# A change to a kernel

A Trainium2 kernel in Tile for eight cores. Each change is traced through the code before it is run; then its result is given, and at the end why.

## The inputs

From the reference program:

~~~python
D_MODEL = 1024
BATCH = 1
SEQ = 1024
DEPTH = 1
SSM_GROUP = 16
SSM_WIDTH = D_MODEL // 2
SSM_GROUPS = SSM_WIDTH // SSM_GROUP
SSM_STATE = 64
CONV_WIDTH = D_MODEL
CONV_K = 3
D_FF = 4 * D_MODEL
NORM_EPS = 1e-6
DT_MIN = 1e-3
DT_MAX = 1e-1
SPLIT_SIZES = (SSM_WIDTH, CONV_WIDTH, CONV_WIDTH, CONV_WIDTH, D_MODEL, D_MODEL)
IN_COLS = sum(SPLIT_SIZES)
SPLIT_POINTS = tuple(int(v) for v in np.cumsum(SPLIT_SIZES)[:-1])
kernel_name = "hybrid_s5_shortconv_gated_block"
~~~

The reference program's inputs, by name, type and shape, before any split over the cores:

~~~text
x: bfloat16 [1, 1024, 1024]
norm_mix_g: bfloat16 [1, 1024]
w_in: bfloat16 [1, 1024, 5632]
b_in: bfloat16 [1, 5632]
lam_re: bfloat16 [1, 32, 64]
lam_im: bfloat16 [1, 32, 64]
log_dt: bfloat16 [1, 32]
ssm_b_re: bfloat16 [1, 32, 64, 16]
ssm_b_im: bfloat16 [1, 32, 64, 16]
ssm_c_re: bfloat16 [1, 32, 16, 64]
ssm_c_im: bfloat16 [1, 32, 16, 64]
ssm_d: bfloat16 [1, 512]
w_glu_a: bfloat16 [1, 512, 1024]
w_glu_b: bfloat16 [1, 512, 1024]
conv_w: bfloat16 [1, 3, 1024]
conv_b: bfloat16 [1, 1024]
w_conv_out: bfloat16 [1, 1024, 1024]
w_out: bfloat16 [1, 1024, 1024]
norm_mlp_g: bfloat16 [1, 1024]
w_ff1: bfloat16 [1, 1024, 4096]
w_ff2: bfloat16 [1, 4096, 1024]
norm_final_g: bfloat16 [1024]
~~~

## The kernel

This version passes the check below. Parts that the changes do not touch are left out, as marked.

~~~python
import contextlib
import concourse.bass as bass
import concourse.tile as tile
from concourse import mybir
from concourse.libnrt import (
    PhysicalAddress,
    get_dma_mask_from_physical,
    logical_to_physical_core_id,
)
from concourse.masks import make_identity
BF = mybir.dt.bfloat16
F32 = mybir.dt.float32
AF = mybir.ActivationFunctionType
OP = mybir.AluOpType
POOL = mybir.EngineType.Pool
ORDERED = {mybir.EngineType.SP, mybir.EngineType.PE, mybir.EngineType.Activation, mybir.EngineType.DVE, POOL}
EPS = 1e-6
MAGIC = 12582912.0
TWO_PI = 6.283185307179586
KEEP = {
    "x_own", "cols", "g_fin", "w_ga", "w_gb", "w_co", "w_o", "w_f1", "x_tl", "pairs", "z_mine", "z_all",
    "c_mine", "c_all", "g_mine0", "g_mine1", "g_all0", "g_all1", "xg", "ident", "sqrt_eps", "colt",
}
def input_shard_spec():
    every = ("core_a", "core_b", "hbm")
    return {
        "lam_re": (None, every, None),
        "lam_im": (None, every, None),
        "log_dt": (None, every),
        "ssm_b_re": (None, every, None, None),
        "ssm_b_im": (None, every, None, None),
        "ssm_c_re": (None, every, None, None),
        "ssm_c_im": (None, every, None, None),
        "ssm_d": (None, every),
        "conv_w": (None, None, every),
        "conv_b": (None, every),
        "w_ff1": (None, None, "hbm"),
        "w_ff2": (None, "hbm", None),
    }
def _peer(arm, rank):
    lg = arm.logical - arm.logical % 8 + rank
    phys = logical_to_physical_core_id(lg, arm.node_id_4, trn_type="TRN2")
    pa = PhysicalAddress.from_phys(phys)
    return pa, get_dma_mask_from_physical(arm.pa.phys, phys)
def kernel(tc: tile.TileContext, ins: dict, outs: list) -> None:
    nc = tc.nc
    out = outs[0]
    v, s, g, te, sy = nc.vector, nc.scalar, nc.gpsimd, nc.tensor, nc.sync
    pid = sy.partition_id()
    pid_g = g.partition_id()
    with (
        tc.tile_pool(name="sb", bufs=1) as sb,
        tc.tile_pool(name="ps", bufs=1, space=bass.MemoryType.PSUM) as pp,
        contextlib.ExitStack() as early_stack,
    ):
        early = early_stack.enter_context(tc.tile_pool(name="early", bufs=1))
        def T(name, shape, dt=BF):
            return (sb if name in KEEP else early).tile(shape, dt, name=name)
        def PS(tag, shape, dt, bufs):
            return pp.tile(shape, dt, name=tag, tag=tag, bufs=bufs)
        fl = lambda t: t[:].rearrange("p a b c -> p (a b c)")
        f3 = lambda t: t.rearrange("p a b -> p (a b)")
        small = lambda name: T(name, [128, 4], F32)
        w_in = T("w_in", [128, 8, 704])
        rows = T("rows", [16, 128])
        rowt = T("rowt", [21, 128])
        u_bias = T("u_bias", [128, 64])
        ldt = T("ldt", [128, 4])
        cnat = T("cnat", [64, 2, 2, 64])
        ynat = T("ynat", [128, 2, 4, 16])
        x_own = T("x_own", [128, 1, 1024])
        x_tl = T("x_tl", [128, 4, 256])
        g_fin = T("g_fin", [128, 256])
        w_ga = T("w_ga", [128, 4, 1024])
        w_gb = T("w_gb", [128, 4, 1024])
        w_co = T("w_co", [128, 8, 1024])
        w_o = T("w_o", [128, 8, 1024])
        w_f1 = T("w_f1", [128, 8, 2048])
        z_mine = T("z_mine", [128, 4, 128])
        z_all = T("z_all", [128, 4, 128])
        c_mine = T("c_mine", [128, 8, 128])
        c_all = T("c_all", [128, 8, 128])
        g_mine = [T("g_mine%d" % i, [128, 8, 128]) for i in range(2)]
        g_all = [T("g_all%d" % i, [128, 8, 128]) for i in range(2)]
        cols = T("cols", [128, 16], F32)
        colt = T("colt", [128, 21], F32)
        g_mix = lambda k: cols[:, k : k + 1]
        lam_re, lam_im = cols[:, 8:12], cols[:, 12:16]
        tcol = lambda i: colt[:, i : i + 1]
        xT_own = [T("xT_own%d" % i, [128, 2, 128]) for i in range(4)]
        xT = [T("xT%d" % i, [128, 8, 2, 128]) for i in range(4)]
        xg = T("xg", [128, 8, 128])
        diag = T("diag", [128, 128])
        ssq = T("ssq", [128, 2], F32)
        rstd = T("rstd", [128, 1], F32)
        warm = T("warm", [128, 512])
        ident = T("ident", [128, 128])
        pw_exp = T("pw_exp", [128, 4], F32)
        preload = T("preload", [128, 1], F32)
        pairs = T("pairs", [128, 128], F32)
        sqrt_eps = T("sqrt_eps", [128, 1], F32)
        V0, V1, V2, V3, V4, V5, V6, V7, NK = 0, 9, 18, 26, 34, 42, 50, 51, 52
        kv = T("kv", [128, NK], F32)
# ... lines 104 to 107 left out
        zwin = T("zwin", [128, 4, 240])
        vbuf = T("vbuf", [128, 10, 128])
        skip = T("skip", [128, 4, 128])
        W2PI = 6.28317
        order = contextlib.ExitStack()
        order.enter_context(tc.manual_schedule(engines=ORDERED))
        xsrc = ins["x"][0].rearrange("(c t) d -> c t d", t=8)
        wsrc = ins["w_in"][0].rearrange("(k p) f -> p k f", p=128)
        def load_lam(e, i, nm):
            e.dma_start(
                out=rows[8 + 4 * i : 12 + 4 * i, :].rearrange("g (h n) -> g h n", h=2),
                in_=ins[nm][0].unsqueeze(1).to_broadcast([4, 2, 64]),
            )
        load_lam(s, 0, "lam_re")
        load_lam(s, 1, "lam_im")
        s.dma_start(out=rows[0:8, :], in_=ins["norm_mix_g"][0].rearrange("(k p) -> k p", p=128))
        s.dma_start(out=ldt[:], in_=ins["log_dt"][0].partition_broadcast(128))
        sy.dma_start(out=x_own[:], in_=xsrc[:, bass.ds(pid, 1), :])
        def load_w(i, base):
            sy.dma_start(
                out=w_in[:, :, 64 + 128 * i : 192 + 128 * i],
                in_=wsrc[:, :, bass.ds(pid * 128 + base, 128)],
            )
        sy.dma_start(out=w_in[:, :, 0:64], in_=wsrc[:, :, bass.ds(pid * 64, 64)])
        load_w(1, 1536)
        load_w(2, 2560)
        for i, cn in enumerate(("ssm_c_re", "ssm_c_im")):
            sy.dma_start(
                out=cnat[:, i, :, :],
                in_=ins[cn][0].rearrange("g c n -> (g c) n").unsqueeze(1).to_broadcast([64, 2, 64]),
            )
        def load_b(e, i, bn):
            for h in range(2):
                e.dma_start(out=ynat[64 * h : 64 * h + 64, i, :, :], in_=ins[bn][0].rearrange("g n c -> n g c"))
        load_b(sy, 0, "ssm_b_re")
        sy.dma_start(out=rowt[0:8, :], in_=ins["norm_mlp_g"][0].rearrange("(k p) -> k p", p=128))
        sy.dma_start(out=rowt[13:16, :], in_=ins["conv_w"][0])
        sy.dma_start(out=rowt[16:17, :], in_=ins["conv_b"][:, :])
        def load_rowt():
            g.dma_start(
                out=rowt[17:21, :].rearrange("g (t a) -> g t a", t=8),
                in_=ins["ssm_d"][0].rearrange("(g a) -> g a", a=16).unsqueeze(1).to_broadcast([4, 8, 16]),
            )
            g.dma_start(out=u_bias[:], in_=ins["b_in"][0, bass.ds(pid_g * 64, 64)].partition_broadcast(128))
        def load_rowt2():
            g.dma_start(
                out=rowt[11:13, :],
                in_=ins["b_in"][0, 3584:5632].rearrange("(r i p) -> i r p", i=2, p=128)[:, bass.ds(pid_g, 1), :],
            )
            g.dma_start(
                out=rowt[8:11, :],
                in_=ins["b_in"][0, 512:3584].rearrange("(i r p) -> i r p", i=3, p=128)[:, bass.ds(pid_g, 1), :],
            )
        def load_tail():
            for n in range(4):
                a = slice(256 * n, 256 * n + 256)
                g.dma_start(
                    out=x_tl[32 * n : 32 * n + 32, :, :],
                    in_=xsrc[:, bass.ds(pid_g, 1), a].rearrange("(b q) o d -> q b (o d)", b=4),
                )
                g.dma_start(out=g_fin[32 * n : 32 * n + 32, :], in_=ins["norm_final_g"][a].partition_broadcast(32))
        def touch(t):
            g.memset(t, 0.0)
        def load_late_w_in():
            touch(w_in[0:1, 0, 64:65])
            load_w(0, 512)
            sy.dma_start(out=w_in[:, :, 448:704], in_=wsrc[:, :, bass.ds(pid * 256 + 3584, 256)])
        def load_glu():
            for dst, name in ((w_gb, "w_glu_b"), (w_ga, "w_glu_a")):
                src = ins[name][0].rearrange("(r g a) d -> g r a d", r=8, g=4)
                for gi in range(4):
                    sy.dma_start(out=dst[:, gi, :], in_=src[gi])
        def load_k8(dst, name, gate):
            src = ins[name][0].rearrange("(k p) d -> p k d", p=128)
            for k in range(8):
                if gate:
                    touch(dst[0:1, k, 0:1])
                sy.dma_start(out=dst[:, k, :], in_=src[:, k, :])
        f1src = ins["w_ff1"][0].rearrange("(k p) f -> p k f", p=128)
        def load_f1(n, gate):
            for i in range(n[0], n[1]):
                h, k = divmod(i, 8)
                a = slice(1024 * h, 1024 * h + 1024)
                if gate:
                    g.memset(w_f1[0:1, k, a.start : a.start + 1], 0.0)
                sy.dma_start(out=w_f1[:, k, a], in_=f1src[:, k, a])
        def xTh(half, k):
            return xT[k % 4][:, 4 * half : 4 * half + 4, k // 4, :]
        def project(half, col):
            ps = PS("mm", [128, 512], F32, 5)
            for k in range(8):
                te.matmul(ps[:], w_in[:, k, col : col + 128], xTh(half, k), start=k == 0, stop=k == 7)
            return ps
        p4 = lambda ps: ps[:].rearrange("p (t c) -> p t c", t=4)
        def gate(ps, half, i):
            s.activation(g_mine[i][:, 4 * half : 4 * half + 4, :], p4(ps), AF.Sigmoid, bias=tcol(11 + i))
        cg = T("cg", [128, 8, 128])
        cb_ = T("cbg", [128, 8, 128])
        halves = [slice(0, 4), slice(4, 8)]
        def conv_gate(half, ps):
            s.activation(cg[:, halves[half], :], p4(ps), AF.Identity, bias=tcol(9))
        def conv_value(half, ps):
            v.scalar_tensor_tensor(out=vbuf[:, 2 + 4 * half : 6 + 4 * half, :], in0=p4(ps), scalar=tcol(10), in1=cg[:, halves[half], :], op0=OP.add, op1=OP.mult)
        def conv_out_gate(half):
            ps = project(half, 64)
            s.activation(cb_[:, halves[half], :], p4(ps), AF.Identity, bias=tcol(8))
        dt_t, lrdt, theta, turns = small("dt_t"), small("lrdt"), small("theta"), small("turns")
# ... lines 215 to 218 left out
        ex = T("ex", [128, 4, NK], F32)
# ... lines 220 to 232 left out
        C1, C2 = 6.28125, 0.0019350051879882812
        C3 = TWO_PI - C1 - C2
        pair_of = lambda t: t.unsqueeze(2).to_broadcast([128, 4, 2])
        per_col = lambda t: t[:].unsqueeze(2).to_broadcast([128, 4, NK])
        per_group = lambda t: t[:].unsqueeze(1).to_broadcast([128, 4, NK])
        def ts(o, i, a, op0, b=None, op1=None):
            if op1 is None:
                v.tensor_scalar(out=o, in0=i, scalar1=a, scalar2=None, op0=op0)
            else:
                v.tensor_scalar(out=o, in0=i, scalar1=a, scalar2=b, op0=op0, op1=op1)
        def reduce_angle(c):
            v.scalar_tensor_tensor(out=theta[:], in0=turns[:], scalar=-c, in1=theta[:], op0=OP.mult, op1=OP.add)
        def rot_fraction(i):
            v.scalar_tensor_tensor(out=rot[:, i], in0=rot[:, i], scalar=-MAGIC, in1=base[:], op0=OP.add, op1=OP.subtract)
        def rot_sine(i):
            s.activation(rot[:, i], rot[:, i], AF.Sin, scale=-W2PI, bias=rb[:, i : i + 1])
        def cmul(e, out_t, n, x1, x2, v1, v2, tag):
            t1 = early.tile([128, 4, n, 16], F32, name=tag + "1", tag=tag + "1", bufs=1)
            t2 = early.tile([128, 4, n, 16], F32, name=tag + "2", tag=tag + "2", bufs=1)
            for tt, xx, vi in ((t1, x1, v1), (t2, x2, v2)):
                a = xx.unsqueeze(2).to_broadcast([128, 4, n, 16])
                b = pwr[:, :, vi : vi + n].unsqueeze(3).to_broadcast([128, 4, n, 16])
                e.tensor_tensor(out=tt[:], in0=a, in1=b, op=OP.mult)
            e.tensor_tensor(out=fl(out_t), in0=fl(t1), in1=fl(t2), op=OP.add)
        def warm_up(n):
            for _ in range(n):
                te.matmul(psw_[:], warm[:, 0:128], warm[:], start=True, stop=True)
        with tc.collective(
            replica_groups=[list(range(8))],
            shared_outs=[t[:] for t in xT] + [z_all[:], c_all[:], g_all[0][:], g_all[1][:]],
            sems=8,
        ) as cc:
            s_x = cc.sems[0:4]
            s_z, s_c, s_g = cc.sems[4], cc.sems[5], cc.sems[6:8]
            v.memset(warm[:], 0.0)
            v.memset(pw_exp[:], -0.5)
            make_identity(nc, ident[:])
            iota = lambda o, pat, base: g.iota(o, pattern=pat, base=base, channel_multiplier=0, allow_small_or_imprecise_dtypes=True)
            iota(kv[:, 0:18].rearrange("p (a b) -> p a b", a=2), [[0, 2], [1, 9]], 0)
            iota(kv[:, 18:34].rearrange("p (a b) -> p a b", a=2), [[0, 2], [1, 8]], 1)
            iota(kv[:, 34:50].rearrange("p (a b) -> p a b", a=2), [[0, 2], [-1, 8]], 7)
# ... lines 274 to 287 left out
            psw_ = PS("mm", [128, 512], F32, 5)
            warm_up(6)
            s.activation(preload[:], pw_exp[:, 0:1], AF.Exp)
            ts(pairs[:, 0:32], ident[:, 0:32], 1.0, OP.mult)
            for n in range(1, 4):
                v.tensor_tensor(out=pairs[:, 0:32], in0=pairs[:, 0:32], in1=ident[:, 32 * n : 32 * n + 32], op=OP.add)
            for n in range(1, 4):
                v.tensor_copy(pairs[:, 32 * n : 32 * n + 32], pairs[:, 0:32])
            load_b(g, 1, "ssm_b_im")
            load_rowt()
            psr = PS("tp", [128, 16], BF, 3)
            te.transpose(psr[:], rows[:], ident[0:16, 0:16])
            v.tensor_copy(cols[:], psr[:])
            warm_up(1)
            xo = x_own[:, 0, :]
            s.activation(cg[:, 0:4].rearrange("p t c -> p (t c)"), xo[:, 512:1024], AF.Square, scale=1.0 / 32, accum_out=ssq[:, 1:2])
            v.scalar_tensor_tensor(
                out=cb_[:, 0:4].rearrange("p t c -> p (t c)"),
                in0=xo[:, 0:512],
                scalar=1.0 / 1024,
                in1=xo[:, 0:512],
                op0=OP.mult,
                op1=OP.mult,
                accum_out=ssq[:, 0:1],
            )
            s.activation(dt_t[:], ldt[:], AF.Exp)
            v.scalar_tensor_tensor(out=rstd[:], in0=ssq[:, 0:1], scalar=EPS, in1=ssq[:, 1:2], op0=OP.add, op1=OP.add)
            g.tensor_tensor(out=rstd[:], in0=rstd[:], in1=pw_exp[:, 0:1], op=OP.pow)
            load_rowt2()
            v.tensor_tensor(out=theta[:], in0=lam_im, in1=dt_t[:], op=OP.mult)
            v.tensor_tensor(out=lrdt[:], in0=lam_re, in1=dt_t[:], op=OP.mult)
            pxg = [PS("mm", [128, 4, 128], BF, 5) for _ in range(2)]
            for k in range(8):
                te.transpose(pxg[k // 4][:, k % 4, :], xo[:, 128 * k : 128 * k + 128], ident[:])
            for b in range(2):
                s.activation(xg[:, 4 * b : 4 * b + 4, :], pxg[b][:], AF.Copy)
            warm_up(1)
            ts(turns[:], theta[:], 1.0 / TWO_PI, OP.mult, MAGIC, OP.add)
            v.tensor_tensor(out=ex[:], in0=per_col(lrdt), in1=per_group(kv), op=OP.mult)
            ts(turns[:], turns[:], -MAGIC, OP.add)
            v.tensor_scalar(out=diag[:], in0=ident[:], scalar1=rstd[:, 0:1], scalar2=None, op0=OP.mult)
            reduce_angle(C1)
            reduce_angle(C2)
            reduce_angle(C3)
            for i in range(4):
                pf = PS("tp", [128, 2, 128], F32, 3)
                for j in range(2):
                    k = i + 4 * j
                    te.matmul(pf[:, j, :], xo[:, 128 * k : 128 * k + 128], diag[:], start=True, stop=True)
                if i % 2 == 0:
                    gain = cols[:, i : i + 5 : 4].unsqueeze(2).to_broadcast([128, 2, 128])
                    v.tensor_tensor(out=xT_own[i][:], in0=pf[:], in1=gain, op=OP.mult)
                else:
                    for j in range(2):
                        s.activation(xT_own[i][:, j, :], pf[:, j, :], AF.Copy, scale=g_mix(i + 4 * j))
                inc = cc.remote_dma_broadcast_einops(xT[i][:], xT_own[i][:], remote_sem=s_x[i], repeat="R p k c -> S p R k c")
                cc.wait_inc(s_x[i], inc, acquire=[xT[i][:]])
            load_late_w_in()
            load_glu()
            load_k8(w_co, "w_conv_out", False)
            warm_up(5)
            pcs = [PS("tp", [128, 64], BF, 3) for _ in range(2)]
            for i in range(2):
                te.transpose(pcs[i][:], cnat[:, i].rearrange("p h n -> p (h n)"), ident[0:64, 0:64])
            warm_up(4)
            s.activation(rho[:], lrdt[:], AF.Exp, scale=8.0)
            s.activation(ex[:], ex[:], AF.Exp)
            ts(f1[:], theta[:], 1.0 / TWO_PI, OP.mult, -0.5, OP.max)
            v.tensor_tensor(out=den[:], in0=lam_re, in1=lam_re, op=OP.mult)
            ts(f1[:], f1[:], 0.5, OP.min, 8.0, OP.mult)
            v.tensor_tensor(out=dn2[:], in0=lam_im, in1=lam_im, op=OP.mult)
            ts(f8r[:], f1[:], MAGIC, OP.add)
            v.tensor_tensor(out=den[:], in0=den[:], in1=dn2[:], op=OP.add)
            ts(f8r[:], f8r[:], -MAGIC, OP.add)
            v.reciprocal(den[:], den[:])
            v.tensor_sub(f8[:], f1[:], f8r[:])
            ts(f1[:], f1[:], 0.125, OP.mult)
            psu = PS("mm", [128, 8, 64], F32, 5)
            pcg = [PS("mm", [128, 512], F32, 5) for _ in range(2)]
            pcv = [PS("mm", [128, 512], F32, 5) for _ in range(2)]
            def column_u(k):
                for t in range(8):
                    te.matmul(psu[:, t, :], xT[k % 4][:, t, k // 4, :], w_in[:, k, 0:64], start=k == 0 and t == 0, stop=k == 7 and t == 7)
            def column_gate(k):
                for h in range(2):
                    te.matmul(pcg[h][:], w_in[:, k, 192:320], xTh(h, k), start=k == 0, stop=k == 7)
            def column_value(h, k):
                te.matmul(pcv[h][:], w_in[:, k, 320:448], xTh(h, k), start=k == 0, stop=k == 7)
            for i in range(4):
                for k in (i, i + 4):
                    column_gate(k)
                if i == 0:
                    for k in (0, 4):
                        column_value(0, k)
                        column_value(1, k)
                if i == 2:
                    pst = PS("tp", [128, 21], BF, 3)
                    te.transpose(pst[:], rowt[:], ident[0:21, 0:21])
                for k in (i, i + 4):
                    column_u(k)
            rest = [(h, k) for h in range(2) for k in (1, 5, 2, 6, 3, 7)]
            def fill(n):
                for _ in range(n):
                    column_value(*rest.pop(0))
            g.tensor_tensor(
                out=base[:],
                in0=f8[:].unsqueeze(2).to_broadcast([128, 4, 128]),
                in1=cidx[:].unsqueeze(1).to_broadcast([128, 4, 128]),
                op=OP.mult,
            )
            v.tensor_tensor(out=cyc[:], in0=per_col(f1), in1=per_group(kv), op=OP.mult)
            v.tensor_tensor(out=cyc[:], in0=cyc[:], in1=per_group(ph), op=OP.add)
            ts(cyr[:], cyc[:], MAGIC, OP.add)
            v.scalar_tensor_tensor(out=cyc[:], in0=cyr[:], scalar=-MAGIC, in1=cyc[:], op0=OP.add, op1=OP.subtract)
            for i in range(2):
# ... lines 403 to 443 left out
            def direct(gi):
                for t in range(8):
                    te.matmul(
                        psd[:, gi, 16 * t : 128],
                        zwin[:, gi, 112 - 16 * t : 240 - 16 * t],
                        ca[:, gi, 0 : 8 - t, :].rearrange("p k a -> p (k a)"),
                        start=t == 0,
                        stop=t == 7,
                    )
# ... lines 453 to 463 left out
            lag = T("lag", [128, 4, 128], F32)
            s.activation(lag[:], psd[:], AF.Copy)
            s.activation(preload[:], pw_exp[:, 0:1], AF.Gelu_apprx_tanh)
            cmul(g, cas, 8, xc[:, 0], xc[:, 1], V2, V3, "ca")
            g.tensor_tensor(out=dl[:], in0=lag[:], in1=skip[:], op=OP.add)
            g.tensor_copy(decay[:], rho[:].unsqueeze(2).to_broadcast([128, 4, 128]))
            g.memset(decay[:, :, 0:1], 0.0)
            xgain = colt[:, 0:8].unsqueeze(2).to_broadcast([128, 8, 128])
            g.tensor_tensor(out=xg[:], in0=xg[:], in1=xgain, op=OP.mult)
            load_tail()
            psw = PS("mm", [128, 4, 128], F32, 5)
            psx = PS("mm", [128, 4, 128], F32, 5)
            for gi in range(4):
                te.matmul(psw[:, gi, :], wT[:, gi, :], uT[:, gi, :], start=True, stop=True)
            for gi in range(4):
                te.matmul(psx[:, gi, :], wTs[:, gi, :], uT[:, gi, :], start=True, stop=True)
            fill(10)
            v1 = T("v1", [128, 4, 128], F32)
            v2 = T("v2", [128, 4, 128], F32)
# ... lines 483 to 488 left out
            p1 = early.tile([128, 4, 128], BF, name="p1", tag="u_p1", bufs=1)
# ... lines 490 to 493 left out
            conv_value(1, pcv[1])
            psy = PS("mm", [128, 4, 128], F32, 5)
            for gi in range(4):
                te.matmul(psy[:, gi, :], dl[:, gi, :], uT[:, gi, :], start=True, stop=False)
                te.matmul(psy[:, gi, 1:128], ca[:, gi, 1:9, :].rearrange("p k a -> p (k a)"), p1[:, gi, 0:127], start=False, stop=False)
                te.matmul(psy[:, gi, 1:128], cas[:, gi].rearrange("p k a -> p (k a)"), p2[:, gi, 0:127], start=False, stop=True)
            s.activation(f3(z_mine[:]), f3(psy[:]), AF.Gelu_apprx_tanh)
            inc = cc.remote_dma_broadcast_einops(z_all[:], z_mine[:], remote_sem=s_z, rearrange="R (S a) g c -> S (R a) g c")
            load_k8(w_o, "w_out", True)
            cc.wait_inc(s_z, inc, acquire=[z_all[:]])
            v.tensor_copy(vbuf[:, 0:2, 1:128], vbuf[:, 8:10, 0:127])
            o1 = T("o1", [128, 8, 128], F32)
            o2 = T("o2", [128, 8, 128], F32)
            ts(o1[:], vbuf[:, 0:8, :], tcol(13), OP.mult, tcol(16), OP.add)
            v.scalar_tensor_tensor(out=o2[:], in0=vbuf[:, 1:9, :], scalar=tcol(14), in1=o1[:], op0=OP.mult, op1=OP.add)
            conv_out_gate(1)
            v.scalar_tensor_tensor(out=o1[:], in0=vbuf[:, 2:10, :], scalar=tcol(15), in1=o2[:], op0=OP.mult, op1=OP.add)
            v.tensor_tensor(out=c_mine[:], in0=o1[:], in1=cb_[:], op=OP.mult)
            inc = cc.remote_dma_broadcast_einops(c_all[:], c_mine[:], remote_sem=s_c, rearrange="R p S c -> S p R c")
            cc.wait_inc(s_c, inc, acquire=[c_all[:]])
            for i in range(2):
                for half in range(2):
                    gate(project(half, 448 + 128 * i), half, i)
                inc = cc.remote_dma_broadcast_einops(g_all[i][:], g_mine[i][:], remote_sem=s_g[i], rearrange="R p S c -> S p R c")
                load_f1(((0, 2), (2, 16))[i], True)
                cc.wait_inc(s_g[i], inc, acquire=[g_all[i][:]])
        early_stack.close()
        early = early_stack.enter_context(tc.tile_pool(name="late", bufs=1, reuse_waits="tile"))
        w_f2 = T("w_f2", [128, 16, 1024])
        src = ins["w_ff2"][0].rearrange("(k p) d -> p k d", p=128)
        for k in range(16):
            sy.dma_start(out=w_f2[:, k, :], in_=src[:, k, :])
        order.close()
        preload2 = T("preload2", [128, 1], F32)
# ... lines 528 to 539 left out
        ) as cc:
# ... lines 541 to 562 left out
            for b in range(2):
                psc = PS("mm", [128, 4, 128], F32, 5)
                for j in range(4):
                    c0 = 512 * b + 128 * j
                    for k in range(8):
                        te.matmul(psc[:, j, :], w_co[:, k, c0 : c0 + 128], c_all[:, k, :], start=k == 0, stop=k == 7)
                a = slice(4 * b, 4 * b + 4)
                yb = early.tile([128, 4, 128], F32, name="yb", tag="yb", bufs=1)
                for i in range(2):
                    v.tensor_tensor(out=by_r(yb[:])[:, :, i, :], in0=by_r(psc[:])[:, :, i, :], in1=g_all[i][:, 4 + 2 * b : 6 + 2 * b, :], op=OP.mult)
                v.tensor_tensor(out=m_t[:, a, :], in0=yb[:], in1=ya[:, a, :], op=OP.add)
            mo = T("mo", [128, 8, 128])
            psos = [PS("mm", [128, 4, 128], F32, 5) for _ in range(2)]
            for kh in range(2):
                for b in range(2):
                    for j in range(4):
                        c0 = 512 * b + 128 * j
                        for k in range(4 * kh, 4 * kh + 4):
                            te.matmul(psos[b][:, j, :], w_o[:, k, c0 : c0 + 128], m_t[:, k, :], start=k == 0 and j == 0, stop=k == 7 and j == 3)
            for b in range(2):
                pso = psos[b]
                for j in range(4):
                    k = 4 * b + j
                    v.scalar_tensor_tensor(out=hg[:, k, :], in0=pso[:, j, :], scalar=tcol(k), in1=xg[:, k, :], op0=OP.mult, op1=OP.add)
                s.activation(mo[:, 4 * b : 4 * b + 4, :], pso[:], AF.Copy)
            for arm in tc.SwitchCoreId([POOL], n=256):
                pa, mask = _peer(arm, (arm.logical % 8) ^ 1)
                cc.remote_dma(hg_p[:], hg[:], remote_sem=s_h, pid=pa.pnc, routing_id=pa.rid, dma_engine_mask=mask)
                cc.wait_inc(s_h, mask.bit_count(), acquire=[hg_p[:]])
            h = T("h", [128, 4, 256], F32)
            sq = T("sqh", [128, 256])
            pth = PS("tp", [128, 4, 2, 128], BF, 3)
            ssq_h = T("ssq_h", [128, 4], F32)
            inv_h = T("inv_h", [128, 4], F32)
            def residual():
                for b in range(4):
                    for j in range(2):
                        for n in range(4):
                            te.transpose(pth[32 * n : 32 * n + 32, b, j, :], mo[:, 2 * n + j, 32 * b : 32 * b + 32], ident[:], tile_position=(0, 32 * n))
                for b in range(2):
                    a = slice(2 * b, 2 * b + 2)
                    v.tensor_tensor(out=f3(h[:, a]), in0=pth[:, a].rearrange("p a b c -> p (a b c)"), in1=f3(x_tl[:, a]), op=OP.add)
                for b in range(4):
                    s.activation(sq[:], h[:, b], AF.Square, accum_out=ssq_h[:, b : b + 1])
            def residual_scale():
                psh = PS("tp", [128, 4], F32, 3)
                te.matmul(psh[:], pairs[:], ssq_h[:], start=True, stop=True)
                v.tensor_scalar(out=ms_h[:], in0=psh[:], scalar1=1.0 / 1024, scalar2=EPS, op0=OP.mult, op1=OP.add)
                v.reciprocal(inv_h[:], ms_h[:])
            f_own = T("f_own", [128, 16, 128])
            f_par = T("f_par", [128, 16, 128])
            for src_t, dst_t, nm in ((hg, f_own, "a"), (hg_p, f_par, "b")):
                for b in range(4):
# ... lines 616 to 622 left out
                    r = early.tile([128, 4, 128], BF, name="relu", tag="relu", bufs=2)
# ... lines 624 to 627 left out
                    if nm == "a" and b == 2:
                        residual_scale()
            def ff2(f_t, b, hook=None, seed=None):
                ps = PS("mm", [128, 256], F32, 5)
                if seed is not None:
# ... lines 633 to 648 left out
            for b in range(4):
                ps = ff2(f_par, b)
                s.activation(part[:, b, :], ps[:], AF.Copy)
                if b % 2 == 1:
                    a = slice(b - 1, b + 1)
                    for arm in tc.SwitchCoreId([POOL], n=256):
                        pa, mask = _peer(arm, (arm.logical % 8) ^ 1)
                        cc.remote_dma(part_p[:, a], part[:, a], remote_sem=s_p[b // 2], pid=pa.pnc, routing_id=pa.rid, dma_engine_mask=mask)
                        cc.wait_inc(s_p[b // 2], mask.bit_count(), acquire=[part_p[:, a]])
            ssf = T("ssf", [128, 4], F32)
            hn = T("hn", [128, 4, 256], F32)
            rf = T("rf", [128, 4], F32)
            def add_partner(b):
                v.scalar_tensor_tensor(out=h[:, b], in0=part_p[:, b], scalar=inv_h[:, b : b + 1], in1=h[:, b], op0=OP.mult, op1=OP.add)
            def add_own(b, ps):
                v.scalar_tensor_tensor(out=h[:, b], in0=ps[:], scalar=inv_h[:, b : b + 1], in1=h[:, b], op0=OP.mult, op1=OP.add)
                s.activation(sq[:], h[:, b], AF.Square, accum_out=ssf[:, b : b + 1])
                v.tensor_tensor(out=hn[:, b], in0=h[:, b], in1=g_fin[:], op=OP.mult)
            def square_last(ps):
                c = inv_h[:, 3:4]
                s.activation(sq[:], ps[:], AF.Square, scale=c, accum_out=ssf[:, 3:4])
                v.scalar_tensor_tensor(out=hn[:, 3], in0=ps[:], scalar=c, in1=g_fin[:], op0=OP.mult, op1=OP.mult)
            def finish(b):
# ... lines 672 to 680 left out
                for arm in tc.SwitchCoreId([POOL], n=256):
                    me = arm.logical % 8
                    if me == 0:
# ... lines 684 to 687 left out
                        for i in range(len(parts)):
                            cc.wait_inc(s_f[b + i], total, acquire=[rank0[:, b]])
                    else:
                        pa, mask = _peer(arm, 0)
# ... lines 692 to 710 left out
        rest = out[0].rearrange("(b q rh rl) d -> b rh q (rl d)", b=4, q=32, rh=4)
# ... lines 712 to 722 left out
~~~

## The check

Each version is built for the chip and then run in the instruction-level simulator with its race detector on. The run must end, and the outputs must be finite and agree with the reference within bounds. A version can fail by a data race, a semaphore race, a deadlock, NaN or inf, wrong values, a read of memory that it has not written, or a refusal by the build. The simulator fills memory that was never written with NaN and refuses most reads of bytes that still belong to an earlier tile. Tile gives a tile its slot at its first write; tiles of one tag take their slots in the order in which the code first writes them, while other ready work may be reordered; a deadlock over slots is found when the kernel is built.

## Change 1, to the kernel above

~~~diff
--- before.py
+++ after.py
@@ -18,12 +18,13 @@
 MAGIC = 12582912.0
 TWO_PI = 6.283185307179586
 KEEP = {
-    "x_own", "cols", "g_fin", "w_ga", "w_gb", "w_co", "w_o", "w_f1", "x_tl", "pairs", "z_mine", "z_all",
-    "c_mine", "c_all", "g_mine0", "g_mine1", "g_all0", "g_all1", "xg", "ident", "sqrt_eps", "colt",
+    "x_own", "cols", "g_fin", "w_ga", "w_gb", "w_co", "w_o", "w_f1", "pairs", "z_mine", "z_all",
+    "c_mine", "c_all", "g_mine0", "g_mine1", "g_all0", "g_all1", "xg", "xr", "ident", "sqrt_eps", "colt",
 }
 def input_shard_spec():
     every = ("core_a", "core_b", "hbm")
     return {
+        "x": (None, every, None),
         "lam_re": (None, every, None),
         "lam_im": (None, every, None),
         "log_dt": (None, every),
@@ -46,8 +47,6 @@
     nc = tc.nc
     out = outs[0]
     v, s, g, te, sy = nc.vector, nc.scalar, nc.gpsimd, nc.tensor, nc.sync
-    pid = sy.partition_id()
-    pid_g = g.partition_id()
     with (
         tc.tile_pool(name="sb", bufs=1) as sb,
         tc.tile_pool(name="ps", bufs=1, space=bass.MemoryType.PSUM) as pp,
@@ -68,8 +67,7 @@
         ldt = T("ldt", [128, 4])
         cnat = T("cnat", [64, 2, 2, 64])
         ynat = T("ynat", [128, 2, 4, 16])
-        x_own = T("x_own", [128, 1, 1024])
-        x_tl = T("x_tl", [128, 4, 256])
+        x_own = T("x_own", [128, 1024])
         g_fin = T("g_fin", [128, 256])
         w_ga = T("w_ga", [128, 4, 1024])
         w_gb = T("w_gb", [128, 4, 1024])
@@ -87,9 +85,11 @@
         g_mix = lambda k: cols[:, k : k + 1]
         lam_re, lam_im = cols[:, 8:12], cols[:, 12:16]
         tcol = lambda i: colt[:, i : i + 1]
-        xT_own = [T("xT_own%d" % i, [128, 2, 128]) for i in range(4)]
-        xT = [T("xT%d" % i, [128, 8, 2, 128]) for i in range(4)]
+        xT_own = [T("xT_own%d" % i, [128, 16, 2, 8]) for i in range(4)]
+        xT = [T("xT%d" % i, [128, 128, 2, 8]) for i in range(4)]
         xg = T("xg", [128, 8, 128])
+        xr_own = T("xr_own", [128, 8, 8, 16])
+        xr = T("xr", [128, 8, 8, 16])
         diag = T("diag", [128, 128])
         ssq = T("ssq", [128, 2], F32)
         rstd = T("rstd", [128, 1], F32)
@@ -111,18 +111,18 @@
         W2PI = 6.28317
         order = contextlib.ExitStack()
         order.enter_context(tc.manual_schedule(engines=ORDERED))
-        xsrc = ins["x"][0].rearrange("(c t) d -> c t d", t=8)
         wsrc = ins["w_in"][0].rearrange("(k p) f -> p k f", p=128)
         def load_lam(e, i, nm):
             e.dma_start(
                 out=rows[8 + 4 * i : 12 + 4 * i, :].rearrange("g (h n) -> g h n", h=2),
                 in_=ins[nm][0].unsqueeze(1).to_broadcast([4, 2, 64]),
             )
-        load_lam(s, 0, "lam_re")
+        s.dma_start(out=x_own[:], in_=ins["x"][0])
+        load_lam(sy, 0, "lam_re")
+        pid = sy.partition_id()
+        pid_g = g.partition_id()
+        s.dma_start(out=rows[0:8, :], in_=ins["norm_mix_g"][0].rearrange("(k p) -> k p", p=128))
         load_lam(s, 1, "lam_im")
-        s.dma_start(out=rows[0:8, :], in_=ins["norm_mix_g"][0].rearrange("(k p) -> k p", p=128))
-        s.dma_start(out=ldt[:], in_=ins["log_dt"][0].partition_broadcast(128))
-        sy.dma_start(out=x_own[:], in_=xsrc[:, bass.ds(pid, 1), :])
         def load_w(i, base):
             sy.dma_start(
                 out=w_in[:, :, 64 + 128 * i : 192 + 128 * i],
@@ -130,7 +130,7 @@
             )
         sy.dma_start(out=w_in[:, :, 0:64], in_=wsrc[:, :, bass.ds(pid * 64, 64)])
         load_w(1, 1536)
-        load_w(2, 2560)
+        sy.dma_start(out=ldt[:], in_=ins["log_dt"][0].partition_broadcast(128))
         for i, cn in enumerate(("ssm_c_re", "ssm_c_im")):
             sy.dma_start(
                 out=cnat[:, i, :, :],
@@ -160,15 +160,15 @@
             )
         def load_tail():
             for n in range(4):
-                a = slice(256 * n, 256 * n + 256)
                 g.dma_start(
-                    out=x_tl[32 * n : 32 * n + 32, :, :],
-                    in_=xsrc[:, bass.ds(pid_g, 1), a].rearrange("(b q) o d -> q b (o d)", b=4),
+                    out=g_fin[32 * n : 32 * n + 32, :],
+                    in_=ins["norm_final_g"][256 * n : 256 * n + 256].partition_broadcast(32),
                 )
-                g.dma_start(out=g_fin[32 * n : 32 * n + 32, :], in_=ins["norm_final_g"][a].partition_broadcast(32))
         def touch(t):
             g.memset(t, 0.0)
         def load_late_w_in():
+            touch(w_in[0:1, 0, 320:321])
+            load_w(2, 2560)
             touch(w_in[0:1, 0, 64:65])
             load_w(0, 512)
             sy.dma_start(out=w_in[:, :, 448:704], in_=wsrc[:, :, bass.ds(pid * 256 + 3584, 256)])
@@ -192,7 +192,7 @@
                     g.memset(w_f1[0:1, k, a.start : a.start + 1], 0.0)
                 sy.dma_start(out=w_f1[:, k, a], in_=f1src[:, k, a])
         def xTh(half, k):
-            return xT[k % 4][:, 4 * half : 4 * half + 4, k // 4, :]
+            return xT[k % 4][:, :, k // 4, 4 * half : 4 * half + 4].rearrange("p c t -> p t c")
         def project(half, col):
             ps = PS("mm", [128, 512], F32, 5)
             for k in range(8):
@@ -259,7 +259,7 @@
                 te.matmul(psw_[:], warm[:, 0:128], warm[:], start=True, stop=True)
         with tc.collective(
             replica_groups=[list(range(8))],
-            shared_outs=[t[:] for t in xT] + [z_all[:], c_all[:], g_all[0][:], g_all[1][:]],
+            shared_outs=[t[:] for t in xT] + [xr[:], z_all[:], c_all[:], g_all[0][:], g_all[1][:]],
             sems=8,
         ) as cc:
             s_x = cc.sems[0:4]
@@ -295,11 +295,7 @@
                 v.tensor_copy(pairs[:, 32 * n : 32 * n + 32], pairs[:, 0:32])
             load_b(g, 1, "ssm_b_im")
             load_rowt()
-            psr = PS("tp", [128, 16], BF, 3)
-            te.transpose(psr[:], rows[:], ident[0:16, 0:16])
-            v.tensor_copy(cols[:], psr[:])
-            warm_up(1)
-            xo = x_own[:, 0, :]
+            xo = x_own[:]
             s.activation(cg[:, 0:4].rearrange("p t c -> p (t c)"), xo[:, 512:1024], AF.Square, scale=1.0 / 32, accum_out=ssq[:, 1:2])
             v.scalar_tensor_tensor(
                 out=cb_[:, 0:4].rearrange("p t c -> p (t c)"),
@@ -310,41 +306,58 @@
                 op1=OP.mult,
                 accum_out=ssq[:, 0:1],
             )
-            s.activation(dt_t[:], ldt[:], AF.Exp)
             v.scalar_tensor_tensor(out=rstd[:], in0=ssq[:, 0:1], scalar=EPS, in1=ssq[:, 1:2], op0=OP.add, op1=OP.add)
             g.tensor_tensor(out=rstd[:], in0=rstd[:], in1=pw_exp[:, 0:1], op=OP.pow)
             load_rowt2()
-            v.tensor_tensor(out=theta[:], in0=lam_im, in1=dt_t[:], op=OP.mult)
-            v.tensor_tensor(out=lrdt[:], in0=lam_re, in1=dt_t[:], op=OP.mult)
+            psr = PS("tp", [128, 16], BF, 3)
+            te.transpose(psr[:], rows[:], ident[0:16, 0:16])
+            v.tensor_copy(cols[:], psr[:])
             pxg = [PS("mm", [128, 4, 128], BF, 5) for _ in range(2)]
             for k in range(8):
                 te.transpose(pxg[k // 4][:, k % 4, :], xo[:, 128 * k : 128 * k + 128], ident[:])
             for b in range(2):
-                s.activation(xg[:, 4 * b : 4 * b + 4, :], pxg[b][:], AF.Copy)
+                s.activation(
+                    xr_own[:, :, 4 * b : 4 * b + 4, :].rearrange("p t k c -> p k c t"),
+                    pxg[b][:].rearrange("p k (c t) -> p k c t", t=8),
+                    AF.Copy,
+                )
             warm_up(1)
-            ts(turns[:], theta[:], 1.0 / TWO_PI, OP.mult, MAGIC, OP.add)
-            v.tensor_tensor(out=ex[:], in0=per_col(lrdt), in1=per_group(kv), op=OP.mult)
-            ts(turns[:], turns[:], -MAGIC, OP.add)
             v.tensor_scalar(out=diag[:], in0=ident[:], scalar1=rstd[:, 0:1], scalar2=None, op0=OP.mult)
-            reduce_angle(C1)
-            reduce_angle(C2)
-            reduce_angle(C3)
             for i in range(4):
                 pf = PS("tp", [128, 2, 128], F32, 3)
                 for j in range(2):
                     k = i + 4 * j
                     te.matmul(pf[:, j, :], xo[:, 128 * k : 128 * k + 128], diag[:], start=True, stop=True)
                 if i % 2 == 0:
-                    gain = cols[:, i : i + 5 : 4].unsqueeze(2).to_broadcast([128, 2, 128])
-                    v.tensor_tensor(out=xT_own[i][:], in0=pf[:], in1=gain, op=OP.mult)
+                    gain = cols[:, i : i + 5 : 4].unsqueeze(2).unsqueeze(3).to_broadcast([128, 2, 16, 8])
+                    v.tensor_tensor(
+                        out=xT_own[i][:].rearrange("p c k t -> p k c t"),
+                        in0=pf[:].rearrange("p k (c t) -> p k c t", t=8),
+                        in1=gain,
+                        op=OP.mult,
+                    )
                 else:
                     for j in range(2):
-                        s.activation(xT_own[i][:, j, :], pf[:, j, :], AF.Copy, scale=g_mix(i + 4 * j))
-                inc = cc.remote_dma_broadcast_einops(xT[i][:], xT_own[i][:], remote_sem=s_x[i], repeat="R p k c -> S p R k c")
+                        s.activation(xT_own[i][:, :, j, :], pf[:, j, :].rearrange("p (c t) -> p c t", t=8), AF.Copy, scale=g_mix(i + 4 * j))
+                inc = cc.remote_dma_broadcast_einops(
+                    xT[i][:].rearrange("p (r c) k t -> p r (c k t)", r=8),
+                    xT_own[i][:].rearrange("p c k t -> p (c k t)"),
+                    remote_sem=s_x[i],
+                    repeat="R p f -> S p R f",
+                )
                 cc.wait_inc(s_x[i], inc, acquire=[xT[i][:]])
             load_late_w_in()
             load_glu()
             load_k8(w_co, "w_conv_out", False)
+            s.activation(dt_t[:], ldt[:], AF.Exp)
+            v.tensor_tensor(out=theta[:], in0=lam_im, in1=dt_t[:], op=OP.mult)
+            v.tensor_tensor(out=lrdt[:], in0=lam_re, in1=dt_t[:], op=OP.mult)
+            ts(turns[:], theta[:], 1.0 / TWO_PI, OP.mult, MAGIC, OP.add)
+            v.tensor_tensor(out=ex[:], in0=per_col(lrdt), in1=per_group(kv), op=OP.mult)
+            ts(turns[:], turns[:], -MAGIC, OP.add)
+            reduce_angle(C1)
+            reduce_angle(C2)
+            reduce_angle(C3)
             warm_up(5)
             pcs = [PS("tp", [128, 64], BF, 3) for _ in range(2)]
             for i in range(2):
@@ -367,7 +380,7 @@
             pcv = [PS("mm", [128, 512], F32, 5) for _ in range(2)]
             def column_u(k):
                 for t in range(8):
-                    te.matmul(psu[:, t, :], xT[k % 4][:, t, k // 4, :], w_in[:, k, 0:64], start=k == 0 and t == 0, stop=k == 7 and t == 7)
+                    te.matmul(psu[:, t, :], xT[k % 4][:, :, k // 4, t], w_in[:, k, 0:64], start=k == 0 and t == 0, stop=k == 7 and t == 7)
             def column_gate(k):
                 for h in range(2):
                     te.matmul(pcg[h][:], w_in[:, k, 192:320], xTh(h, k), start=k == 0, stop=k == 7)
@@ -376,19 +389,16 @@
             for i in range(4):
                 for k in (i, i + 4):
                     column_gate(k)
-                if i == 0:
-                    for k in (0, 4):
-                        column_value(0, k)
-                        column_value(1, k)
                 if i == 2:
                     pst = PS("tp", [128, 21], BF, 3)
                     te.transpose(pst[:], rowt[:], ident[0:21, 0:21])
                 for k in (i, i + 4):
                     column_u(k)
-            rest = [(h, k) for h in range(2) for k in (1, 5, 2, 6, 3, 7)]
+            rest = [(h, k) for h in range(2) for k in (0, 4, 1, 5, 2, 6, 3, 7)]
             def fill(n):
                 for _ in range(n):
                     column_value(*rest.pop(0))
+            fill(4)
             g.tensor_tensor(
                 out=base[:],
                 in0=f8[:].unsqueeze(2).to_broadcast([128, 4, 128]),
@@ -468,8 +478,6 @@
             g.tensor_tensor(out=dl[:], in0=lag[:], in1=skip[:], op=OP.add)
             g.tensor_copy(decay[:], rho[:].unsqueeze(2).to_broadcast([128, 4, 128]))
             g.memset(decay[:, :, 0:1], 0.0)
-            xgain = colt[:, 0:8].unsqueeze(2).to_broadcast([128, 8, 128])
-            g.tensor_tensor(out=xg[:], in0=xg[:], in1=xgain, op=OP.mult)
             load_tail()
             psw = PS("mm", [128, 4, 128], F32, 5)
             psx = PS("mm", [128, 4, 128], F32, 5)
@@ -499,6 +507,7 @@
                 te.matmul(psy[:, gi, 1:128], cas[:, gi].rearrange("p k a -> p (k a)"), p2[:, gi, 0:127], start=False, stop=True)
             s.activation(f3(z_mine[:]), f3(psy[:]), AF.Gelu_apprx_tanh)
             inc = cc.remote_dma_broadcast_einops(z_all[:], z_mine[:], remote_sem=s_z, rearrange="R (S a) g c -> S (R a) g c")
+            inc_x = cc.remote_dma_broadcast_einops(xr[:], xr_own[:], remote_sem=s_c, rearrange="R p S k c -> S p R k c")
             load_k8(w_o, "w_out", True)
             cc.wait_inc(s_z, inc, acquire=[z_all[:]])
             v.tensor_copy(vbuf[:, 0:2, 1:128], vbuf[:, 8:10, 0:127])
@@ -510,13 +519,16 @@
             v.scalar_tensor_tensor(out=o1[:], in0=vbuf[:, 2:10, :], scalar=tcol(15), in1=o2[:], op0=OP.mult, op1=OP.add)
             v.tensor_tensor(out=c_mine[:], in0=o1[:], in1=cb_[:], op=OP.mult)
             inc = cc.remote_dma_broadcast_einops(c_all[:], c_mine[:], remote_sem=s_c, rearrange="R p S c -> S p R c")
-            cc.wait_inc(s_c, inc, acquire=[c_all[:]])
+            cc.wait_inc(s_c, inc + inc_x, acquire=[c_all[:], xr[:]])
             for i in range(2):
                 for half in range(2):
                     gate(project(half, 448 + 128 * i), half, i)
                 inc = cc.remote_dma_broadcast_einops(g_all[i][:], g_mine[i][:], remote_sem=s_g[i], rearrange="R p S c -> S p R c")
                 load_f1(((0, 2), (2, 16))[i], True)
                 cc.wait_inc(s_g[i], inc, acquire=[g_all[i][:]])
+                if i == 0:
+                    xgain = colt[:, 0:8].unsqueeze(2).unsqueeze(2).to_broadcast([128, 8, 8, 16])
+                    g.tensor_tensor(out=xg[:].rearrange("p k (r c) -> p k r c", r=8), in0=xr[:].rearrange("p r k c -> p k r c"), in1=xgain, op=OP.mult)
         early_stack.close()
         early = early_stack.enter_context(tc.tile_pool(name="late", bufs=1, reuse_waits="tile"))
         w_f2 = T("w_f2", [128, 16, 1024])
@@ -571,7 +583,8 @@
                 for i in range(2):
                     v.tensor_tensor(out=by_r(yb[:])[:, :, i, :], in0=by_r(psc[:])[:, :, i, :], in1=g_all[i][:, 4 + 2 * b : 6 + 2 * b, :], op=OP.mult)
                 v.tensor_tensor(out=m_t[:, a, :], in0=yb[:], in1=ya[:, a, :], op=OP.add)
-            mo = T("mo", [128, 8, 128])
+            mo = T("mo", [128, 8, 128], F32)
+            h_t = T("h_t", [128, 8, 128])
             psos = [PS("mm", [128, 4, 128], F32, 5) for _ in range(2)]
             for kh in range(2):
                 for b in range(2):
@@ -589,6 +602,14 @@
                 pa, mask = _peer(arm, (arm.logical % 8) ^ 1)
                 cc.remote_dma(hg_p[:], hg[:], remote_sem=s_h, pid=pa.pnc, routing_id=pa.rid, dma_engine_mask=mask)
                 cc.wait_inc(s_h, mask.bit_count(), acquire=[hg_p[:]])
+            for b in range(2):
+                a = slice(4 * b, 4 * b + 4)
+                g.tensor_tensor(
+                    out=h_t[:, a, :].rearrange("p k (r c) -> p k r c", r=8),
+                    in0=mo[:, a, :].rearrange("p k (r c) -> p k r c", r=8),
+                    in1=xr[:, :, a, :].rearrange("p r k c -> p k r c"),
+                    op=OP.add,
+                )
             h = T("h", [128, 4, 256], F32)
             sq = T("sqh", [128, 256])
             pth = PS("tp", [128, 4, 2, 128], BF, 3)
@@ -598,10 +619,10 @@
                 for b in range(4):
                     for j in range(2):
                         for n in range(4):
-                            te.transpose(pth[32 * n : 32 * n + 32, b, j, :], mo[:, 2 * n + j, 32 * b : 32 * b + 32], ident[:], tile_position=(0, 32 * n))
+                            te.transpose(pth[32 * n : 32 * n + 32, b, j, :], h_t[:, 2 * n + j, 32 * b : 32 * b + 32], ident[:], tile_position=(0, 32 * n))
                 for b in range(2):
                     a = slice(2 * b, 2 * b + 2)
-                    v.tensor_tensor(out=f3(h[:, a]), in0=pth[:, a].rearrange("p a b c -> p (a b c)"), in1=f3(x_tl[:, a]), op=OP.add)
+                    v.tensor_copy(f3(h[:, a]), pth[:, a].rearrange("p a b c -> p (a b c)"))
                 for b in range(4):
                     s.activation(sq[:], h[:, b], AF.Square, accum_out=ssq_h[:, b : b + 1])
             def residual_scale():
~~~

### Trace

1. Hunks in order.
   - KEEP drops `x_tl` and adds `xr`; `"x"` is sharded on tokens; `partition_id()` moves down.
   - `x_own` becomes [128,1024], `xT_own[i]` [128,16,2,8], `xT[i]` [128,128,2,8]; new `xr_own` and `xr` are [128,8,8,16].
   - Startup DMAs are reordered; `ldt` goes to `sy`; `load_w(2, 2560)` moves behind a touch; `load_tail` loses `x_tl`.
   - `xTh` and `column_u` use strided views; `xr` joins `shared_outs`.
   - `psr` and the theta chain move; `xg` is no longer written from `pxg`, which now feeds `xr_own`.
   - `column_value` for k=0,4 moves into `rest`, with an extra `fill(4)`.
   - A second broadcast uses `s_c`; `xg` is formed after `s_g[0]`.
   - `mo` becomes F32; new `h_t`; `residual` copies instead of adding.

2. Which tokens are held now? Core pid has rows 128·pid+p. With n=8c+t, p splits into c'=p//8, t=p%8, and c=16·pid+c'. The SSM parameters use the same `every` order and are paired with `w_in` columns at `pid * 64`, so shard index and pid agree. Core 3's p=21 is token 405, so c=50, t=5; and 16·3+2=50.

3. Is `xT` laid out as its readers expect? `pf[:, j, :]` is [d, token] scaled by `diag`. The write views it as `"p k (c t) -> p k c t"` into `xT_own` viewed `"p c k t -> p k c t"`, both [128,2,16,8], and `gain` is broadcast to that shape. On odd i, `xT_own[i][:, :, j, :]` is [128,16,8], like its input. The broadcast moves f=16·2·8=256 elements into `"p (r c) k t -> p r (c k t)"`, so rank r fills c=16r..16r+15. `xTh(1, 5)` reads `xT[1][:, :, 1, 4:8]` as [128,4,128], the old t-then-c order. `column_u` takes `[:, :, k // 4, t]`, [128,128] with step 16. Later dims are steps within the partition, which the Trainium skill's SBUF page allows; the stride costs speed. Indices agree for k=0, 5, 7.

4. Does `xr` hold the tokens formerly loaded as t=pid? `xr_own` viewed `"p t k c -> p k c t"` over `4 * b : 4 * b + 4` is [128,4,16,8], matching `pxg[b]`. It is an SBUF write by ScalarE from bf16 PSUM. `"R p S k c -> S p R k c"` gives core S, in `xr[p,R,k,c']`, token c=16R+c', t=S. `xg` viewed `"p k (r c) -> p k r c"` takes `xr` as `"p r k c -> p k r c"`: [128,8,8,16] throughout, and `xgain` has two inserted dims before its broadcast. GpSimd touches only SBUF here. Same tokens as before.

5. Can the `s_c` wait pass early? Two broadcasts increment it: `inc_x`, then `inc`. There is one wait:
   `cc.wait_inc(s_c, inc + inc_x, acquire=[c_all[:], xr[:]])`.
   A mixture such as all of c and half of x remains below the sum. Only the last increment of both transfers meets it, so no partial arrival releases either buffer. The danger in the Trainium skill's DMA page, an intermediate threshold filled by a later transfer, needs a smaller wait on this semaphore, and none is printed. `s_c` is read nowhere else in the printed first collective.

6. Can `w_f2` overwrite `xr_own`, which lives in `early`, while its send to a slow peer is in flight? Local arrivals do not prove local sends landed. Pool's code order, held by `manual_schedule`, is: x send, c send, `wait_inc(s_c)`, g0 send, `wait_inc(s_g[0])`, the i=1 send and touches. A peer's g0 send follows its full `s_c` wait, which includes this core's x slice. This core's `s_g[0]` wait needs every peer's g0. Then `g.memset(w_f1[0:1, k, ...])` for i=2 gates a `sy` DMA, and the `w_f2` DMAs come after that on `sy`. The chain covers every peer through waited semaphores, assuming the wait sits in Pool order. Peers write `xr` as a listed shared output, and no local compute instruction writes it.

7. Is `load_w(2, 2560)` late for its readers or part of a cycle? `touch(w_in[0:1, 0, 320:321])` is on Pool after the four `s_x` waits; the DMA overwrites that element under a write dependency. `sy` stalls only there, after lam_re, `ldt`, `cnat` and the rowt pieces. Columns 320:448 are read only by `column_value`, first in `fill(4)`. Broadcast inputs need x, rows, `ident` and `pw_exp`, none behind the touch. No cycle appears.

8. Does `rest` come out right? It has 16 entries, h0 then h1, each k=0,4,1,5,2,6,3,7. The start is k=0 first, the stop k=7 last. `fill(4)` pops (0,0),(0,4),(0,1),(0,5), leaving 12, the old length, for the remaining calls. From there h0 needs four pops instead of six, and h1 ends on the twelfth as before, so neither half finishes later than before. The two halves occupy separate `mm` tiles.

9. Do the slots hold? `pcg` takes two at i=0, `psu` one, `pcv[0]` one at `fill(4)`; `pcv[1]` is first written eight pops into `rest`. Formerly all five were live at i=0. Around the printed `fill(10)`, `pcv[0]`, `pcv[1]`, `psw` and `psx` make four. The hidden lines 403 to 463 may hold another `mm` tile and a `fill`; nothing printed makes a circular wait. For `tp`, `psr` is still first, then the four `pf`; `pf` number 2 reuses `psr` after the copy to `cols`.

10. Is the moved chain written before read? `dt_t` follows `ldt`; `theta` and `lrdt` follow `cols` and `dt_t`; `turns` gets both operations before `reduce_angle`; `ex` is multiplied before its Exp, and `rho` follows `lrdt`. VectorE waits on ScalarE's `dt_t`, whose earlier work is the `xr_own` and odd `xT_own` copies from PE. PE needs no theta there. It closes.

11. Second phase: `mo` is written F32 from `pso`, and GpSimd adds `xr[:, :, a, :]` as [128,4,8,16] into bf16 `h_t`. Both h_t halves cover k 0..7. Column 32b+q of k=2n+j becomes partition 32n+q, block b, half j, as `x_tl` had it. Input and `pth` are both bf16, with 32-partition outputs at quadrants. The Pool add follows the partner `s_h` wait, but the partner's send depends on `hg`, not on `h_t`, so the pair cannot block each other. `h` is now rounded once to bf16, about 0.4% at most; before, only `mo` was rounded. The final norm does not amplify it.

12. Names and space: `x_tl` has no remaining printed reader, and `pid` is defined before its first printed use. Lines 528 to 562, the seed part of `ff2` and part of `finish` are unseen. Per partition, KEEP swaps one 2 KiB tile for another, `early` gains 2 KiB and `late` 4 KiB; totals cannot be formed.

13. Weighing: token mapping, shapes, the semaphore sum and source lifetime all close. The riskiest new access is the cross-core `xr` write fed from `xr_own` on shared `s_c`; the line `cc.wait_inc(s_c, inc + inc_x, acquire=[c_all[:], xr[:]])` closes it, with the later g0 exchange protecting the source. Residual doubt lies with the hidden slot order and rounding. The forecast is that the version passes.

Verdict before the run: it passes the check (chance of passing: 82 in 100).

### Result

The version passed the check.

## Why change 1 passed

A near version read memory that it had not written, or went out of bounds:

~~~text
concourse.bass_interp.WorkerFailure: Worker process crashed during simulation: 1 (exit code 1), 2 (exit code 1), 3 (exit code 1), 4 (exit code 1), 5 (exit code 1), 6 (exit code 1), 7 (exit code 1), 8 (exit code 1)
Worker 1 raised RuntimeError: Attempt to read data for sbuf tensor w_in_103 (id: 6) accessed memory that's uninitialized
(The other workers' errors are in this exception's `raised`, and on stderr.)
~~~

From that version to this one:

~~~diff
--- before.py
+++ after.py
@@ -168,4 +168,6 @@
             g.memset(t, 0.0)
         def load_late_w_in():
+            touch(w_in[0:1, 0, 320:321])
+            load_w(2, 2560)
             touch(w_in[0:1, 0, 64:65])
             load_w(0, 512)
@@ -388,8 +390,4 @@
                 for k in (i, i + 4):
                     column_gate(k)
-                if i == 0:
-                    for k in (0, 4):
-                        column_value(0, k)
-                        column_value(1, k)
                 if i == 2:
                     pst = PS("tp", [128, 21], BF, 3)
@@ -397,8 +395,9 @@
                 for k in (i, i + 4):
                     column_u(k)
-            rest = [(h, k) for h in range(2) for k in (1, 5, 2, 6, 3, 7)]
+            rest = [(h, k) for h in range(2) for k in (0, 4, 1, 5, 2, 6, 3, 7)]
             def fill(n):
                 for _ in range(n):
                     column_value(*rest.pop(0))
+            fill(4)
             g.tensor_tensor(
                 out=base[:],
~~~

The easiest place to break was `w_in`. The change replaces the early `load_w(2, 2560)` with the `ldt` load, so columns 320:448 (64 + 128·2 to 192 + 128·2) need another writer. `column_value` reads exactly those columns: `w_in[:, k, 320:448]`.

The line that keeps it right is the new `load_w(2, 2560)` in `load_late_w_in()`. That call stands in the code before the first `column_value`, now in `fill(4)`. Tile tracks the write and makes the PE read wait for the DMA. `touch(w_in[0:1, 0, 320:321])` writes one element and only holds the DMA back; it does not initialise the block.

The near version lacked this touch and load, and ran `column_value` at `i == 0` with no printed writer of those columns. All eight workers crashed; the shown message names `w_in_103` as uninitialized. It gives no columns, but the only load that the diff adds writes 320:448, and `column_value` is the only printed reader of them. The rule, that memory must be written before it is read, comes from the check and the message.

Moving the k = 0 and 4 products into `rest` is not what initialises the block. With `load_late_w_in()` already ahead in the code, the old `i == 0` place would probably also be ordered, merely stalling PE (not run).

On a chip. No chip run of this version is shown, and a pass in the simulator leaves that open.

The trace in hindsight. Step 7 decided the `w_in` risk: it named the late DMA, its columns and the first reader. Step 13 ranked `xr` as riskiest instead.

Step 6 is false: "A peer's g0 send follows its full `s_c` wait". `cc.wait_inc` executes nothing by default; on Pool the first printed wait for `xr` is its read into `xg`, after the g0 send. Nor does `s_g[0]` hold the touches. Step 13's "later g0 exchange protecting the source" falls with it.

Step 7's "`sy` stalls only there" is false: the touch on column 64 and the gated `w_o` and `w_f1` loads also hold it. Its "after the four `s_x` waits" is true of the code order only: those waits execute nothing, so they do not hold the touch.

Step 11's Pool add "follows the partner `s_h` wait" is false, since that wait holds no engine.

The pass settles the hidden slots and rounding for this check only. Steps 9 and 12 rested on left-out lines.

To carry over. When a load is moved out of a startup sequence, list the exact columns each later matmul reads and confirm a real load of them, not a one-element touch, stands before the first reader. Do not count a default `cc.wait_inc` by itself as holding an engine or a later send; later accesses to its `acquire=` buffers do wait.
